# A change to a kernel

A Trainium2 kernel in raw Bass. Each change is traced through the code before it is run; then its result is given, and at the end why.

## The inputs

From the reference program:

~~~python
D_MODEL = 1024
BATCH = 1
SEQ = 1024
DEPTH = 1
DEC_BATCH = 8
DEC_SEQ = 1
PAST_LEN = 8192
PAGE_SIZE = 128
MIX_WIDTH = D_MODEL
HEAD_DIM = 64
RWKV_WIDTH = MIX_WIDTH // 2
RWKV_HEADS = RWKV_WIDTH // HEAD_DIM
RWKV_DECAY_LORA = 64
RWKV_A_LORA = 64
RWKV_GATE_LORA = 128
RWKV_GN_EPS = 64e-5
SWA_WIDTH = MIX_WIDTH - RWKV_WIDTH
SWA_HEADS = SWA_WIDTH // HEAD_DIM
SWA_KV_HEADS = 2
SWA_GROUP = SWA_HEADS // SWA_KV_HEADS
WINDOW = 128
ROPE_THETA = 10000.0
ATTN_SCALE = HEAD_DIM ** -0.5
D_FF = 2816
CONV_WIDTH = 3
NORM_EPS = 1e-6
MASK_VALUE = -1e30
RWKV_SIZES = (RWKV_WIDTH, RWKV_WIDTH, RWKV_WIDTH, RWKV_DECAY_LORA, RWKV_A_LORA, RWKV_GATE_LORA)
RWKV_COLS = sum(RWKV_SIZES)
SWA_SIZES = (SWA_WIDTH, SWA_KV_HEADS * HEAD_DIM, SWA_KV_HEADS * HEAD_DIM)
PROJ_COLS = RWKV_COLS + sum(SWA_SIZES)
kernel_name = 'hymba_rwkv7_swa_sink_convffn_step'
~~~

The reference program's inputs, by name, type and shape:

~~~text
x_prompt: float32 [1, 1024, 1024]
x_sample: float32 [8, 1, 1024]
state_rwkv_wkv: float32 [1, 8, 8, 64, 64]
state_rwkv_shift: float32 [1, 8, 1792]
cache_swa_k: float32 [1, 8, 128, 2, 64]
cache_swa_v: float32 [1, 8, 128, 2, 64]
state_ffn_conv: float32 [1, 8, 2, 5632]
c_prompt: float32 [1, 1024]
c_sample: float32 [8, 1024]
w_ada: float32 [1, 1024, 6144]
b_ada: float32 [1, 6144]
norm_pre_mix: float32 [1, 1024]
norm_post_mix: float32 [1, 1024]
norm_pre_ffn: float32 [1, 1024]
norm_post_ffn: float32 [1, 1024]
w_in: float32 [1, 1024, 2560]
rwkv_mu: float32 [1, 1792]
rwkv_w0: float32 [1, 512]
rwkv_w_up: float32 [1, 64, 512]
rwkv_a0: float32 [1, 512]
rwkv_a_up: float32 [1, 64, 512]
rwkv_g_up: float32 [1, 128, 512]
rwkv_k_k: float32 [1, 512]
rwkv_k_a: float32 [1, 512]
rwkv_r_k: float32 [1, 8, 64]
rwkv_ln_w: float32 [1, 512]
rwkv_ln_b: float32 [1, 512]
swa_sinks: float32 [1, 8]
w_out: float32 [1, 1024, 1024]
ffn_w_up: float32 [1, 1024, 5632]
ffn_conv_w: float32 [1, 3, 5632]
ffn_conv_b: float32 [1, 5632]
ffn_w_down: float32 [1, 2816, 1024]
~~~

## The kernel

This version passes the check below. Parts that the changes do not touch are left out, as marked.

~~~python
from contextlib import ExitStack
import numpy as np
import concourse.bass as bass
from concourse import mybir
F32 = mybir.dt.float32
F32R = mybir.dt.float32r
U32 = mybir.dt.uint32
BF16 = mybir.dt.bfloat16
ALU = mybir.AluOpType
ACT = mybir.ActivationFunctionType
AX = mybir.AxisListType
P = 128
# ... lines 13 to 24 left out
FC = FF // P
# ... lines 26 to 58 left out
def build_program(nc, io):
    ctx = ExitStack()
    with ctx:
# ... lines 62 to 145 left out
        (U, Z), at2 = place([("U", [P, 2, N], F32), ("Z", [P, 2, N], F32)], SQ_AT)
# ... lines 147 to 193 left out
        def slices(ap):
            return ap.rearrange("p (s t) -> p s t", s=3)
        def three(bank_set):
            return ps[:, 3 * bank_set:3 * bank_set + 3, 0:SL]
# ... lines 198 to 220 left out
        S = {}
# ... lines 222 to 314 left out
        def s(name):
            if name not in S:
                S[name] = sem(name)
            return S[name]
# ... lines 319 to 337 left out
        TAIL_ROOM = ((U, 0, 0), (U, 0, 1), (U, 0, 2), (Z, 0, 0), (Z, 0, 1), (Z, 1, 0), (Z, 1, 1), (U, 1, 0), (Z, 0, 2),
                     (Z, 1, 2), (U, 1, 1), (U, 1, 2))
# ... lines 340 to 346 left out
        WEIGHTS = ("B1", "T12", "B2", "T34")
        def product_done(n, name):
            return s("seven"), len(PRODUCTS) * (n - 2) + PRODUCTS.index(name) + 1
        def weights_low(n, name):
            return s("w7_lo"), 4 * (n - 2) + WEIGHTS.index(name) + 1
        def weights_high(n, name):
            return s("w7_hi"), 4 * (n - 2) + WEIGHTS.index(name) + 1
# ... lines 354 to 365 left out
        def convs(n):
            return s("conv_done"), 2 * n + 2
# ... lines 368 to 385 left out
        def _(sp):
# ... lines 387 to 490 left out
            def gated_out(n):
                sp.wait_ge(s("g_done"), n + 1)
# ... lines 493 to 496 left out
            sp.wait_ge(s("ffn_mm"), 3)
# ... lines 498 to 529 left out
            for q in range(3 * PAIRS):
# ... lines 531 to 533 left out
                elif q == 4:
                    sp.wait_ge(s("conv_done"), 2 * FC)
# ... lines 536 to 552 left out
        def _(pe):
# ... lines 554 to 567 left out
            def product(bank_set, w, x, x_ready=None, order=range(KD)):
                for k in order:
                    if x_ready is not None:
                        pe.wait_ge(*x_ready(k))
                    for n, (a, b) in enumerate(((0, 0), (0, 1), (1, 0))):
                        for t in range(3):
                            mm = nc.tensor.matmul(ps[:, 3 * bank_set + t, 0:SL], w[:, a, k * P:(k + 1) * P],
# ... lines 575 to 941 left out
            def out_rows(n, rows):
                bank_set = n % 2
                for k in rows:
# ... lines 945 to 948 left out
                    for term, (a, b) in enumerate(((0, 0), (0, 1), (1, 0))):
                        for t in range(3):
                            mm = nc.tensor.matmul(ps[:, 3 * bank_set + t, 0:SL], spl[:, n % 2, a, k * P:(k + 1) * P],
# ... lines 952 to 997 left out
            def first_up(t):
                for m in range(2):
# ... lines 1000 to 1003 left out
                    if t == 2:
                        mm.then_inc(s("ffn_mm"), 1)
# ... lines 1006 to 1020 left out
            for m in range(2, 4):
                pe.wait_ge(s("w3_lo"), m + 1)
                pe.wait_ge(s("up_out"), m - 1)
                product(m % 2, spl3[:, m % 3], XS[:]).then_inc(s("ffn_mm"), 1)
# ... lines 1025 to 1044 left out
            def up_pair(n):
# ... lines 1046 to 1052 left out
                if first:
                    pe.wait_ge(s("up_out"), 3)
# ... lines 1055 to 1060 left out
                if first:
                    pe.wait_ge(s("h2_lo"), 3 * KD + 9)
                    pe.wait_ge(s("up_out"), 4)
                block_product(n, "P7", 3, 0, XT3)
                pe.wait_ge(*weights_low(n, "B2"))
# ... lines 1066 to 1114 left out
        def _(act):
# ... lines 1116 to 1127 left out
            def ada_out(g, bank):
# ... lines 1129 to 1131 left out
                nc.scalar.activation(ada_row[:], ps[:, bank, :], ACT.Copy).then_inc(s("ada_row"), 1)
# ... lines 1133 to 1141 left out
            inverse_root(slices(rs[:]), three(1), eps[:, 0:1], 1.0 / D).then_inc(std_ready, 1)
            for g in range(1, ADA_A // 4):
                ada_out(g, 6 + g % 2)
            def whi(slot2, slot4):
                nc.scalar.activation(spl[:, slot2, 0], raw[:, slot4], ACT.Copy).then_inc(w_hi, 1)
# ... lines 1147 to 1149 left out
            for k in range(KD):
                act.wait_ge(h_ready, k + 1)
                nc.scalar.activation(XS[:, k, 0], xT[:, k], ACT.Copy).then_inc(h_hi, 1)
            def evac(n):
                act.wait_ge(proj_ready, n + 1)
                nc.scalar.activation(slices(PT[:, ORDER[n], PO:PW]), three(n % 2), ACT.Copy).then_inc(proj_out, 1)
# ... lines 1156 to 1169 left out
            for n in range(2):
                act.wait_ge(s("v_turns"), n + 1)
                nc.scalar.activation(VA[:, 4 * n:4 * n + 4, :], ps[:, 6 + n, :].rearrange("p (i c) -> p i c", c=P),
                                     ACT.Copy).then_inc(s("v_turned"), 1)
            act.wait_ge(s("kvrow_turned"), 1)
            nc.scalar.activation(kvrow[:], ps[0:NS, 6, 0:2 * P].rearrange("p (i c) -> p i c", c=P),
                                 ACT.Copy).then_inc(s("kvrow_ready"), 1)
# ... lines 1177 to 1184 left out
            def move(u):
# ... lines 1186 to 1190 left out
                nc.scalar.activation(PR[:, u % 2, :, kt, :],
                                     ps[:, 4:6, :].rearrange("p b (j k c) -> p (b j) k c", k=2, c=P)[:, :, kt, :],
                                     ACT.Copy).then_inc(s("probs_turned"), 1)
            def mixed_out(i):
                act.wait_ge(s("valued"), i + 1)
                nc.scalar.activation(PT[:, 14:18, PO + i * P:PO + (i + 1) * P],
                                     ps[:, 6, :].rearrange("p (j c) -> p j c", c=P),
                                     ACT.Copy).then_inc(s("mixed"), 1)
            def piece_of(piece, j, x):
# ... lines 1200 to 1203 left out
                if piece == "decay":
# ... lines 1205 to 1209 left out
                    nc.scalar.activation(slices(F0[:]), ps[:, 4:7, 0:SL], ACT.Sigmoid, bias=param("rwkv_w0", j)
# ... lines 1211 to 1213 left out
                elif piece == "rate" and x == 1:
                    nc.scalar.preload_act_table_set(SIGMOIDS)
                    act.wait_ge(*nth("p_rate", j + 1))
                    nc.scalar.activation(slices(F1[:]), ps[:, 4:7, 0:SL], ACT.Sigmoid, bias=param("rwkv_a0", j)
                                         ).then_inc(signal("sig_rate"), 1)
                    nc.scalar.preload_act_table_set(LOG_EXP)
                elif piece == "rate":
                    if j >= 1:
# ... lines 1222 to 1225 left out
                        nc.scalar.activation(slices(F1[:]), ps[:, 4:7, 0:SL], ACT.Sigmoid, bias=param("rwkv_a0", j)
# ... lines 1227 to 1237 left out
                elif piece == "floor":
                    if x != 2:
                        act.wait_ge(*nth("p_norm", j + 1))
                        nc.scalar.activation(slices(F3), ps[:, 4:7, 0:SL], ACT.Relu, bias=eps[:, 3:4]).then_inc(signal("k_floor"), 1)
# ... lines 1242 to 1261 left out
                elif piece == "values":
# ... lines 1263 to 1265 left out
                    nc.scalar.activation(vTm.rearrange("p (e z u) c -> p z e (u c)", e=2, z=2),
                                         ps[:, 4:6, :].rearrange("p z (e x) -> p z e x", e=2), ACT.Copy).then_inc(signal("v_tokens"), 1)
                elif piece == "turn_sample":
                    act.wait_ge(s("smp_turns"), 1)
                    nc.scalar.activation(SM48, ps[0:48, 6, :], ACT.Copy).then_inc(s("sm48_ready"), 1)
# ... lines 1271 to 1274 left out
                elif piece == "p1b":
                    act.wait_ge(*nth("p0_mm", n))
                    nc.scalar.activation(by_parity(bT[par][:, u]), narrow(half, 0), ACT.Copy).then_inc(signal("bt_out"), 1)
                elif piece == "p0":
                    act.wait_ge(*nth("p0_mm", n))
                    nc.scalar.activation(by_parity(VI[:, 0, u]), narrow(half, 1), ACT.Copy).then_inc(signal("at_out"), 1)
                elif piece == "p2b":
                    act.wait_ge(*nth("p2b_mm", n))
                    nc.scalar.activation(by_parity(kTm[par][:, u]), narrow(half, 0), ACT.Copy
                                         ).then_inc(signal("kt_out"), 1)
                elif piece == "W1":
                    act.wait_ge(*nth("W1_mm", n))
                    nc.scalar.activation(by_parity(VI[:, 1, u]), narrow(half, 1), ACT.Copy
# ... lines 1288 to 1294 left out
                elif piece == "X":
                    act.wait_ge(*nth("X_mm", n))
                    nc.scalar.activation(by_parity(MP[:, u]), narrow(half, 0), ACT.Copy).then_inc(signal("x_out"), 1)
                elif piece == "Q":
                    act.wait_ge(*nth("Q_mm", n))
                    nc.scalar.activation(VJ[:, :, u].rearrange("p x u c -> p u x c"), two_wide(half), ACT.Copy
                                         ).then_inc(signal("q_out"), 1)
                elif piece == "EO":
# ... lines 1303 to 1306 left out
                    nc.scalar.activation(ET[:, u], out[:, :, par], ACT.Copy).then_inc(signal("e_out"), 1)
                    o = PT[:, 8 + j, PO + half * 512:PO + half * 512 + 512].rearrange("p (u z c) -> p z u c", z=2, c=C)
                    nc.scalar.activation(o, by_parity(out[:, :, 1 - par]), ACT.Copy).then_inc(signal("o_part"), 1)
# ... lines 1310 to 1327 left out
            def sample_attention(n):
                if n == 0:
                    act.wait_ge(s("sample_att"), ATT_AT["keys_turned"])
                    nc.scalar.activation(KTs[:], ps[:, 4:6, :].rearrange("p b (i c) -> p (b i) c", c=P),
                                         ACT.Copy).then_inc(s("sample_att"), 1)
                elif n == 1:
                    act.wait_ge(s("sample_att"), ATT_AT["scored"])
                    nc.scalar.activation(sS[:].rearrange("p (b v g) -> p v b g", v=2, g=4),
                                         ps[:, 6:8, 0:32].rearrange("p v (b g) -> p v b g", g=4), ACT.Copy).then_inc(s("sample_att"), 1)
# ... lines 1337 to 1340 left out
                elif n == 3:
                    act.wait_ge(s("sample_att"), ATT_AT["probs_turned"])
                    nc.scalar.activation(sPT[:], ps[:, 7, 0:64], ACT.Copy).then_inc(s("sample_att"), 1)
                elif n == 4:
                    act.wait_ge(s("sample_att"), ATT_AT["valued"])
                    nc.scalar.activation(PT[:, 14:18, PO + T:PW], ps[:, 7, 0:32].rearrange("p (b j) -> p j b", j=4),
                                         ACT.Copy).then_inc(s("sample_att"), 1)
# ... lines 1348 to 1354 left out
            def gn_log(j):
                act.wait_ge(s("gn_var"), j + 1)
                nc.scalar.activation(slices(XG[j]), three(VAR_SET[j]), ACT.Ln, bias=eps[:, 1:2], scale=1.0 / HD
# ... lines 1358 to 1361 left out
            def mix_hi_a(k):
                if k == 4:
                    act.wait_ge(*nth("ar_out", 2 * NJ))
                nc.scalar.activation(XS[:, k, 0], PT[:, 10 + k, PO:PW], ACT.Copy).then_inc(s("mix_hi_a"), 1)
            def mix_hi_r(j):
                act.wait_ge(s("gated"), j + 1)
                nc.scalar.activation(XS[:, j, 0, 0:T], PT[:, j, PO:PO + T], ACT.Copy).then_inc(s("mix_hi_r"), 1)
            def take_out():
                act.wait_ge(s("sample_norm"), SAMPLE_AT["turned"])
                nc.scalar.activation(SGATE, ps[:, 6, NJ * NS:2 * NJ * NS].rearrange("p (j b) -> p j b", b=NS), ACT.Copy
                                     ).then_inc(s("sample_norm"), 1)
                nc.scalar.activation(SOUT, ps[:, 6, 0:NJ * NS].rearrange("p (j b) -> p j b", b=NS), ACT.Copy
# ... lines 1374 to 1384 left out
            def hi_samples():
                act.wait_ge(s("sample_norm"), SAMPLE_AT["y"])
                act.wait_ge(s("gated"), 3)
                nc.scalar.activation(XS[:, 0:NJ, 0, T:N], SCEN, ACT.Copy).then_inc(s("sample_norm"), 1)
            def whi_out(n):
                if n < 2:
# ... lines 1391 to 1393 left out
                    nc.scalar.activation(spl[:, n, 0], out_raw[:, n], ACT.Copy).then_inc(w_hi, 1)
# ... lines 1395 to 1432 left out
            for n in range(FULL):
                act.wait_ge(s("out_ready"), n + 1)
                whi_out(n + 2)
                if n >= 2:
                    act.wait_ge(s("wo_added"), n - 1)
                nc.scalar.activation(slices(sq2[:, n % 2]), three(n % 2), ACT.Square).then_inc(s("wo_sq"), 1)
            def out_square(t, n):
                act.wait_ge(s("out_third"), out_thirds(t, n))
                if t == 0:
                    act.wait_ge(s("wo_added"), n - 1)
                nc.scalar.activation(sq2[:, n % 2, THIRDS[t]], ps[:, 3 * (n % 2) + t, 0:SL], ACT.Square).then_inc(s("wo_sq"), 1)
            def out_log(t):
                act.wait_ge(s("wo_total"), t + 1)
                nc.scalar.activation(rsC[:, THIRDS[t]], ps[:, 6 + t % 2, 0:SL], ACT.Ln, bias=eps[:, 0:1], scale=1.0 / D
                                     ).then_inc(s("log1"), 1)
            def out_root(t):
                act.wait_ge(s("log1"), t + 1)
                nc.scalar.activation(rsC[:, THIRDS[t]], rsC[:, THIRDS[t]], ACT.Exp, scale=-0.5).then_inc(s("rs1"), 1)
            def x1_square(t, u):
                if u < 2:
                    act.wait_ge(s("x1_low"), t + 1)
                else:
                    act.wait_ge(s("x1_high"), HALF * t + 2 * u - 2)
                if t >= 1:
                    act.wait_ge(s("sq_summed"), of_third(t - 1, 2 * u + 1))
                nc.scalar.activation(X1a[:, 2 * u:2 * u + 2], X2[:, 2 * u:2 * u + 2, THIRDS[t]], ACT.Square
                                     ).then_inc(s("x1_sq"), 1)
            def x1_log(t):
                act.wait_ge(s("sq_summed"), of_third(t, KD - 1))
                nc.scalar.activation(ps[:, 7 - t % 2, 0:SL], ps[:, 7 - t % 2, 0:SL], ACT.Ln, bias=eps[:, 0:1], scale=1.0 / D
                                     ).then_inc(s("log2"), 1)
            def x1_root(t):
                act.wait_ge(s("log2"), t + 1)
                nc.scalar.activation(ps[:, 7 - t % 2, 0:SL], ps[:, 7 - t % 2, 0:SL], ACT.Exp, scale=-0.5).then_inc(s("rs2"), 1)
            def high_h(t, k):
                act.wait_ge(s("h2_ready"), of_third(t, k))
                nc.scalar.activation(XS[:, k, 0, THIRDS[t]], MO[:, k, THIRDS[t]], ACT.Identity, bias=mod[:, 24 + k, 0:1]
                                     ).then_inc(s("h2_hi"), 1)
            def w3(m_slot, in_count, used):
                act.wait_ge(s(f"raw3_in{m_slot}"), in_count * 16)
                if used is not None:
                    act.wait_ge(s("ffn_mm"), used)
                nc.scalar.activation(spl3[:, m_slot, 0], raw3[:, m_slot], ACT.Copy).then_inc(s("w3_hi"), 1)
            out_square(0, FULL)
            out_square(0, FULL + 1)
            out_square(1, FULL)
            out_log(0)
            out_root(0)
            out_square(1, FULL + 1)
            out_square(2, FULL)
            out_log(1)
            out_root(1)
            for u in range(4):
                x1_square(0, u)
                if u == 1:
                    out_square(2, FULL + 1)
            w3(0, 1, None)
            x1_log(0)
            out_log(2)
            x1_root(0)
            out_root(2)
            w3(1, 1, None)
            for u in range(4):
                x1_square(1, u)
            for k in range(KD):
                high_h(0, k)
                if k == 3:
                    x1_log(1)
                    x1_root(1)
                if k >= 4:
                    x1_square(2, k - 4)
            for k in range(KD):
                high_h(1, k)
                if k == 3:
                    x1_log(2)
                    x1_root(2)
            w3(2, 1, None)
            for k in range(KD):
                high_h(2, k)
            nc.scalar.preload_act_table_set(SILUS)
            def tap(chunk):
                return {"bias": col(PARAM_AT["ffn_conv_b"][0], chunk), "scale": col(PARAM_AT["ffn_conv_w"][0] + 2 * 2 * FC, chunk)}
            def evac_up(c, chunk, job, bank_set):
# ... lines 1516 to 1521 stand in the diff
                    nc.scalar.activation(dst[:, :, 0], src, ACT.Copy).then_inc(s("h2_hi"), 1)
                else:
                    for k in range(HALF):
                        nc.scalar.activation(dst[:, k, 0], src[:, k], ACT.Identity, bias=biases[k]).then_inc(s("h2_hi"), 1)
            def weights_hi(n, name):
                slot = WEIGHTS.index(name)
                if n == 2:
                    act.wait_ge(s("h2_lo"), 3 * KD + 10)
                else:
                    act.wait_ge(*product_done(n - 1, ("P2", "P5", "P3", "P4")[slot]))
                if slot in (0, 2):
                    act.wait_ge(*raw7_in(n, slot // 2))
                    src = raw7(n, slot // 2)
                else:
                    act.wait_ge(*weight_sum(n, slot + 1))
                    src = TS[:, slot - 1:slot + 1].rearrange("p i c -> p (i c)")
                nc.scalar.activation(OPS[:, slot, 0], src, ACT.Copy).then_inc(s("w7_hi"), 1)
            def block_out(n, name, dst):
                act.wait_ge(*product_done(n, name))
                nc.scalar.activation(dst, ps[:, product_bank(n, name), 0:SL], ACT.Copy).then_inc(s("block_copy"), 1)
            def scale_z(c, chunk):
                nc.scalar.activation(Z[:, c], U[:, c], ACT.Identity, **tap(chunk)).then_inc(s("z_scaled"), 1)
            def scale_za(n):
                act.wait_ge(*block_summed(n, "c21"))
                act.wait_ge(*block_copied(n, "r0"))
                act.wait_ge(s("g_out"), 16 * n)
                scale_z(0, n)
            def scale_zb(n):
                act.wait_ge(*block_summed(n, "c12"))
                act.wait_ge(*block_copied(n, "r1"))
                act.wait_ge(s("g_done"), n)
                scale_z(1, FC + n)
            def silu(n):
                act.wait_ge(s("conv_done"), 1 if n == 0 else 2 * n + 2)
                nc.scalar.activation(Z[:, 0], Z[:, 0], ACT.Silu).then_inc(s("silu_done"), 1)
            act.wait_ge(s("ffn_mm"), 1)
            w3(0, 2, 1)
            evac_up(0, 0, 1, 0)
            evac_up(1, FC, 2, 1)
            act.wait_ge(s("x1_out"), 16 * 3)
            act.wait_ge(s("h2_lo"), 3 * KD)
            act.wait_ge(s("sum_bias"), 1)
            lower, upper = MO[:, 0:HALF], MO[:, HALF:KD]
            sum_high(XT2, lower[:, :, THIRDS[0]], [mod[:, 28 + k, 0:1] for k in range(HALF)], 3)
            sum_high(XT1, upper[:, :, THIRDS[1]], [sc_mod[:, k:k + 1] for k in range(HALF)], 1)
# ... lines 1567 to 1576 stand in the diff
                if q < 4:
                    act.wait_ge(*product_done(FC - 1, ("P2", "P5", "P3", "P4")[q]))
                if q == 23:
                    act.wait_ge(*down_done(21))
                elif q >= 24:
                    act.wait_ge(*down_done(q - 2))
                elif q >= 3:
                    act.wait_ge(*down_done(q - 3))
                act.wait_ge(*down_in(q))
                if g < 2:
                    nc.scalar.activation(OPS[:, i, 0].rearrange("p (f c) -> p f c", f=2), W_RAW[q % 3][:, :, 0:HALF * P], ACT.Copy
                                         ).then_inc(s("down_hi"), 1)
                else:
                    nc.scalar.activation(OPS[:, i], W_RAW[q % 3][:], ACT.Copy).then_inc(s("down_hi"), 1)
# ... lines 1591 to 1599 stand in the diff
                silu(n - 1)
                block_out(n, "R0", U[:, 0, THIRDS[2]])
                if n < FC - 1:
                    weights_hi(n + 1, "B1")
                    weights_hi(n + 1, "T12")
                else:
                    down_high(0)
                    down_high(1)
                block_out(n, "R1", U[:, 1, THIRDS[2]])
                if n < FC - 1:
                    weights_hi(n + 1, "B2")
                scale_zb(n)
            scale_za(FC - 1)
            down_high(2)
            silu(FC - 1)
            nc.scalar.preload_act_table_set(LOG_EXP)
            def tail_root(t):
                act.wait_ge(s("sq_total"), t + 1)
                nc.scalar.activation(RS[t], ps[:, total_bank(t), 0:SL], ACT.Ln, bias=eps[:, 0:1], scale=1.0 / D
                                     ).then_inc(s("log_read"), 1)
                act.wait_ge(s("log_read"), t + 1)
                nc.scalar.activation(RS[t], RS[t], ACT.Exp, scale=-0.5).then_inc(s("std2"), 1)
            def squares(first, count):
                for n in range(first, first + count):
                    t, k = LANDED[n]
                    act.wait_ge(s("tail_out"), n + 1)
                    if n >= 12:
                        t0, k0 = LANDED[n - 12]
                        if k0 < SUMMED[t0]:
                            act.wait_ge(s("sq_added"), ADDED[t0, k0])
                        else:
                            act.wait_ge(s("sq_total"), t0 + 1)
                    nc.scalar.activation(tail_square(n), acc[:, k, THIRDS[t]], ACT.Square).then_inc(s("sq_c"), 1)
            for q in range(3, 3 * PAIRS):
                down_high(q)
                if q == PAIRS + 1:
                    act.wait_ge(s("g_out"), 16 * FC)
                    squares(0, KD)
                elif q == 2 * PAIRS:
                    squares(KD, KD)
                elif q == 2 * PAIRS + 1:
                    tail_root(0)
                    tail_root(1)
            squares(2 * KD, KD)
            tail_root(2)
        @block.gpsimd
        def _(pool):
            pool.wait_ge(proj_ready, PC)
            nc.gpsimd.memset(DW[:], 0.0).then_inc(s("d_zero"), 1)
            pool.wait_ge(s("d_zero"), 1)
            nc.gpsimd.memset(DW[:].rearrange("p r x -> p (r x)")[:, 0:BLK * BLK:BLK + 1], 1.0).then_inc(s("sets"), 1)
            nc.gpsimd.memset(keep[:], 1.0).then_inc(s("d_zero"), 1)
            pool.wait_ge(s("d_zero"), 2)
            nc.gpsimd.memset(keep[:, 0:T:C], 0.0).then_inc(s("sets"), 1)
            def small_copies(j):
                pool.wait_ge(*nth("kf", j + 1))
                pool.wait_ge(*nth("kk", j + 1))
                for n, src in ((0, F3), (2, F4(j)), (3, F1), (4, PT[:, j, PO:PW]), (5, PT[:, 8 + j, PO:PW])):
                    ins = nc.gpsimd.tensor_copy(SMP[:, j, n, :], src[:, T:N])
                ins.then_inc(s("smp_ready"), 1)
            def whole_decay(j):
                pool.wait_ge(*nth("exp_r", j + 1))
                if j >= 2:
                    pool.wait_ge(s("state_ready"), NCH * (j - 1))
                nc.gpsimd.tensor_tensor(Aff[j % 2], const("eye").unsqueeze(1).broadcast_to([P, NCH, C]),
                                        R[j % 2][:, :, C - 1:C].broadcast_to([P, NCH, C]), ALU.mult).then_inc(s("aff"), 1)
            def solve(j, part):
                for q in (2 * part + 1, 2 * part + 2):
                    x = dtmp[:, 0:q * (BLK - 1 - q)].rearrange("p (r x) -> p r x", x=q)
                    pool.wait_ge(s("d_step"), j * D_STEPS + 2 * q + 2)
                    nc.gpsimd.tensor_tensor(x, DA[:, q + 1:BLK, q:q + 1].broadcast_to([P, BLK - 1 - q, q]),
                                            DW[:, q:q + 1, 0:q].broadcast_to([P, BLK - 1 - q, q]), ALU.mult
                                            ).then_inc(s("d_step"), 1)
                    pool.wait_ge(s("d_step"), j * D_STEPS + 2 * q + 3)
                    nc.gpsimd.tensor_tensor(DW[:, q + 1:BLK, 0:q], DW[:, q + 1:BLK, 0:q], x, ALU.add
                                            ).then_inc(s("d_step"), 1)
            for j in range(-1, NJ):
                for piece, x in order(j):
                    if piece == "solve":
                        for part in range((BLK - 2) // 2):
# ... lines 1680 to 1735 left out
            def weight_sums(n):
# ... lines 1737 to 1739 left out
                if n == 2:
                    pool.wait_ge(s("ffn_mm"), 2)
# ... lines 1742 to 1778 left out
        def _(dve):
# ... lines 1780 to 1898 left out
            def piece_of(piece, j, x):
# ... lines 1900 to 1924 left out
                elif piece == "bonus":
                    dve.wait_ge(*nth("p_bonus", j + 1))
                    nc.vector.tensor_tensor(slices(k), ps[:, 4:7, 0:SL], slices(v), ALU.mult).then_inc(signal("bonus"), 1)
# ... lines 1928 to 1960 left out
                    nc.vector.tensor_tensor(MkT[:, u], two_wide(half)[:, :, 1 - par], all8(const("after")), ALU.mult
                                            ).then_inc(signal("mkt_out"), 1)
# ... lines 1963 to 2060 left out
            def centre(j):
                dve.wait_ge(s("gn_mean"), j + 1)
                nc.vector.scalar_tensor_tensor(slices(PT[:, j, PO:PW]), three(j % 2), -1.0 / HD,
                                               slices(PT[:, 8 + j, PO:PW]), ALU.mult, ALU.add).then_inc(s("centred"), 1)
# ... lines 2065 to 2071 left out
            def gated(j):
# ... lines 2073 to 2076 left out
                else:
                    Y = PT[:, j, PO:PW]
                    nc.vector.tensor_tensor(slices(Y), three(j % 2), slices(Y), ALU.mult).then_inc(s("gated"), 1)
# ... lines 2080 to 2156 left out
            for n in range(FULL):
                low_out(n + 2)
                dve.wait_ge(s("wo_sq"), n + 1)
                link(nc.vector.tensor_scalar(slices(MO[:, n]), three(n % 2), gate[:, 0, n, 0:1], None, ALU.mult))
# ... lines 2161 to 2194 left out
                dve.wait_ge(s("rs2"), t + 1)
                if t == 2:
                    mo = MO[:, :, T:N]
                    dve.wait_ge(s("x1_low"), 3)
                    dve.wait_ge(s("x1_high"), 3 * HALF)
                    link(nc.vector.tensor_tensor(mo, X2[:, :, T:N], over_rows(rs2, w, SL), ALU.mult))
                    link(nc.vector.tensor_tensor(mo, mo, gs2[:, :, 1:9], ALU.mult))
                    link(nc.vector.tensor_tensor(mo, mo, mod[:, 24:32, 1:9], ALU.add))
                for k in range(KD):
                    if k == 0:
                        dve.wait_ge(s("x1_low"), t + 1)
                    elif k >= HALF:
                        dve.wait_ge(s("x1_high"), HALF * t + k - HALF + 1)
                    own = slice(t * SL, t * SL + w)
                    nc.vector.scalar_tensor_tensor(MO[:, k, own], X2[:, k, own], gs2[:, k, 0:1], rs2[:, 0:w], ALU.mult, ALU.mult
                                                   ).then_inc(s("h2_ready"), 1)
                    if k >= 1:
                        low_h(t, k - 1)
                low_h(t, KD - 1)
            out_gated(0, FULL)
            out_gated(0, FULL + 1)
            out_gated(1, FULL)
            scaled(0)
            out_gated(1, FULL + 1)
            out_gated(2, FULL)
            scaled(1)
            out_gated(2, FULL + 1)
            low3(0, 1)
            scaled(2)
            low3(1, 2)
            normed(0)
            normed(1)
            low3(2, 3)
            normed(2)
            nc.vector.tensor_tensor(sc_mod[:], mod[:, 24:28, 0], mod[:, 28:32, 0], ALU.add).then_inc(s("sum_bias"), 1)
            dve.wait_ge(s("sum_bias"), 1)
            dve.wait_ge(s("h2_lo"), 3 * KD)
            dve.wait_ge(s("conv_in"), 16)
            def taps(n):
                a = PARAM_AT["ffn_conv_w"][0] + n * 2 * FC
                return par[:, a:a + 2 * FC].unsqueeze(2).broadcast_to([P, 2 * FC, NS])
            cu = ftail[:, :, 0:NS]
            link(nc.vector.tensor_tensor(conv_add[:], conv_st[:, 0], taps(0), ALU.mult))
            link(nc.vector.tensor_tensor(cu, conv_st[:, 1], taps(1), ALU.mult))
            link(nc.vector.tensor_tensor(conv_add[:], conv_add[:], cu, ALU.add))
            def conv(c, chunk, ready, count):
                dve.wait_ge(s(ready), count)
                z, u = Z[:, c], U[:, c]
                for n in (1, 0):
                    d = CW - 1 - n
                    a = PARAM_AT["ffn_conv_w"][0] + n * 2 * FC
                    link(nc.vector.scalar_tensor_tensor(z[:, d:T], u[:, 0:T - d], col(a, chunk), z[:, d:T],
                                                        ALU.mult, ALU.add))
                link(nc.vector.tensor_copy(at_chunk(ftail, chunk), u[:, T - 2:N]))
                nc.vector.tensor_tensor(z[:, T:N], z[:, T:N], at_chunk(conv_add, chunk), ALU.add
                                        ).then_inc(s("conv_done"), 1)
            def gated_up(n):
                dve.wait_ge(s("silu_done"), n + 1)
                dve.wait_ge(*convs(n))
                nc.vector.tensor_tensor(Z[:, 0], Z[:, 0], Z[:, 1], ALU.mult).then_inc(s("g_done"), 1)
            def sum_low(dst, src, biases, at):
                for k in range(HALF) if biases is not None else ():
                    dve.wait_ge(s("h2_hi"), 3 * KD + at + k + 1)
                    nc.vector.scalar_tensor_tensor(dst[:, k, 1], src[:, k], biases[k], dst[:, k, 0].bitcast(F32), ALU.add, ALU.subtract
                                                   ).then_inc(s("h2_lo"), 1)
                if biases is None:
                    dve.wait_ge(s("h2_hi"), 3 * KD + at + 1)
                    nc.vector.tensor_tensor(dst[:, :, 1], src, dst[:, :, 0].bitcast(F32), ALU.subtract).then_inc(s("h2_lo"), 1)
            def weights_lo(n, name):
                slot = WEIGHTS.index(name)
                dve.wait_ge(*weights_high(n, name))
                src = raw7(n, slot // 2) if slot in (0, 2) else TS[:, slot - 1:slot + 1].rearrange("p i c -> p (i c)")
                nc.vector.tensor_tensor(OPS[:, slot, 1], src, OPS[:, slot, 0].bitcast(F32), ALU.subtract).then_inc(s("w7_lo"), 1)
            def block_in(n, name, dst, x):
                dve.wait_ge(*product_done(n, name))
                nc.vector.tensor_tensor(dst, ps[:, product_bank(n, name), 0:SL], x[:], ALU.add).then_inc(s("block_sum"), 1)
            low3(0, 4)
            conv(0, 0, "up_out", 1)
            lower, upper = MO[:, 0:HALF], MO[:, HALF:KD]
            sum_low(XT2, lower[:, :, THIRDS[0]], [mod[:, 28 + k, 0:1] for k in range(HALF)], 0)
# ... lines 2275 to 2285 stand in the diff
                x = G_SPLIT[q % 3]
                dve.wait_ge(s("down_hi"), 2 * q + 1)
                if g < 2:
                    nc.vector.tensor_tensor(OPS[:, i, 1].rearrange("p (f c) -> p f c", f=2), W_RAW[q % 3][:, :, 0:HALF * P],
                                            OPS[:, i, 0].bitcast(F32).rearrange("p (f c) -> p f c", f=2), ALU.subtract
                                            ).then_inc(s("down_lo"), 1)
                else:
                    nc.vector.tensor_tensor(OPS[:, i + 1], W_RAW[q % 3][:], OPS[:, i].bitcast(F32), ALU.subtract
                                            ).then_inc(s("down_lo"), 1)
                dve.wait_ge(s("down_hi"), 2 * q + 2)
                nc.vector.tensor_tensor(x[:, 0:w, 1], G_RAW[q % 3][:, 0:w], x[:, 0:w, 0].bitcast(F32), ALU.subtract
                                        ).then_inc(s("down_lo"), 1)
            def last_block(n):
                dve.wait_ge(*block_summed(n, "u3"))
                block_in(n, "P4", U[:, 0, THIRDS[1]], u3)
# ... lines 2301 to 2313 stand in the diff
                if n < FC - 1:
                    weights_lo(n + 1, "B1")
                dve.wait_ge(*block_summed(n, "u2"))
                block_in(n, "P5", u4[:], u2)
                if n < FC - 1:
                    weights_lo(n + 1, "T12")
                else:
                    down_low(0)
                block_in(n, "P7", u3[:], u2)
                dve.wait_ge(*block_summed(n, "u3"))
                block_in(n, "P5", U[:, 1, THIRDS[1]], u3)
                if n == FC - 1:
                    down_low(1)
                dve.wait_ge(*block_summed(n, "u4"))
                block_in(n, "P3", U[:, 1, THIRDS[0]], u4)
# ... lines 2329 to 2336 stand in the diff
                for n in range(first, first + count):
                    t, k = LANDED[n]
                    dve.wait_ge(s("tail_mm"), n + 1)
                    nc.vector.tensor_copy(acc[:, k, THIRDS[t]], ps[:, BANKS[n % KD], 0:SL]).then_inc(s("tail_out"), 1)
            def tail_samples():
                out, x1 = acc[:, :, T:N], X1[2][:, :, T - 2 * SL:SL]
                link(nc.vector.tensor_tensor(out, out, over_rows(RS[2], T - 2 * SL, SL), ALU.mult))
                link(nc.vector.tensor_tensor(out, out, gate[:, 1, :, 1:9], ALU.mult))
                link(nc.vector.tensor_tensor(out, out, x1, ALU.add))
            def tail_norm(t, k):
                w = min(SL, T - t * SL)
                y = acc[:, k, t * SL:t * SL + w]
                if k == 0:
                    dve.wait_ge(s("std2"), t + 1)
                    dve.wait_ge(s("x1_in"), 16 * 3)
                    if t == 2:
                        tail_samples()
                if sums_on_pool(t, k):
                    nc.vector.scalar_tensor_tensor(y, y, gate[:, 1, k, 0:1], RS[t][:, 0:w], ALU.mult, ALU.mult
                                                   ).then_inc(s("y_scaled"), 1)
                else:
                    scaled = ps[:, BANKS[sums_before(t, k, False) % 2], 0:w]
                    link(nc.vector.scalar_tensor_tensor(scaled, y, gate[:, 1, k, 0:1], RS[t][:, 0:w], ALU.mult, ALU.mult))
                    nc.vector.tensor_tensor(y, scaled, X1[t][:, k, 0:w], ALU.add).then_inc(s("y_ready"), 1)
            for q in range(3, 3 * PAIRS):
                down_low(q)
                if q == PAIRS + 1:
                    land(0, KD)
                elif q == 2 * PAIRS:
                    land(KD, KD)
                elif q >= 2 * PAIRS + 3:
                    for x in TAIL[2 * (q - 25):2 * (q - 25) + 2]:
                        tail_norm(*x)
            land(2 * KD, KD)
            for x in TAIL[2 * KD:]:
                tail_norm(*x)
def _consts():
    i = np.arange(P)
    c = {}
    c["ident"] = np.eye(P)
    c["pick9"] = (i[:, None] % 32 == np.arange(9)[None, :])
    c["headsum"] = (i[:, None] // HD == i[None, :] // HD)
    c["ones"] = np.ones((P, P))
    t = np.arange(C)
    c["beyond"] = (i % C // BLK)[:, None] < t[None, :] // BLK
    c["side"] = np.stack([i % C < C // 2, i % C >= C // 2], 1)
    c["half"] = np.stack([i % 32 < BLK, i % 32 >= BLK], 1)
    c["after"] = (i % C)[:, None] < t[None, :]
    c["upto"] = (i % C)[:, None] <= t[None, :]
    c["eye"] = (i % C)[:, None] == t[None, :]
    k = np.arange(2 * P)[None, :]
    c["window"] = np.where((k <= i[:, None] + P) & (k > i[:, None]), 0.0, MASKED)
    out = np.concatenate([np.asarray(c[n], np.float32).reshape(P, w) for n, w in CONSTS], 1)
    low = np.arange(BLK)[:, None] > np.arange(BLK)[None, :]
    return out, np.ascontiguousarray(np.broadcast_to(low, (P, BLK, BLK))).astype(np.uint32)
def _rope(past):
    pos = np.concatenate([np.arange(T), np.full(NS, past)]).astype(np.float32)
    half = HD // 2
    inv = (10000.0 ** (-np.arange(half) / half)).astype(np.float32)
    ang = (pos[:, None] * inv[None, :]).astype(np.float32)
    cos, sin = np.cos(ang.astype(np.float64)).T, np.sin(ang.astype(np.float64)).T
    d = np.arange(P)
    sign = np.where(d % HD < half, -1.0, 1.0)[:, None]
    return np.stack([cos[d % half], sin[d % half] * sign], 1).astype(np.float32)
def _features(a):
    a = np.asarray(a)
    return np.moveaxis(a.reshape(a.shape[:-1] + (-1, P)), -1, 0)
def _tiles(w):
    k, n = w.shape[0] // P, w.shape[1] // P
    return np.ascontiguousarray(w.reshape(k, P, n, P).transpose(2, 1, 0, 3)).reshape(n, P, k * P)
def host_arrays(v):
    v = {k: np.asarray(a) for k, a in v.items()}
    a = {}
    x = np.concatenate([v["x_prompt"][0], v["x_sample"][:, 0]], 0)
    a["xT"] = np.ascontiguousarray(_features(x).transpose(0, 2, 1))
    c = np.concatenate([v["c_prompt"], v["c_sample"]], 0)
    a["cT"] = np.ascontiguousarray(_features(c).transpose(0, 2, 1))
    a["ada"] = np.ascontiguousarray(v["w_ada"][0].reshape(4, 2, P, 12, 512).transpose(3, 0, 2, 1, 4)).reshape(48, P, D)
    pair = np.concatenate([np.r_[j * HD:(j + 1) * HD, (4 + j) * HD:(5 + j) * HD] for j in range(4)])
    q0 = RC * P
# ... lines 2417 to 2474 left out
~~~

## The check

Each version is built for the chip and then run in the instruction-level simulator with its race detector on. The run must end, and the outputs must be finite and agree with the reference within bounds. A version can fail by a data race, a semaphore race, a deadlock, NaN or inf, wrong values, a read of memory that it has not written, or a refusal by the build. The simulator fills memory that was never written with NaN and refuses most reads of bytes that still belong to an earlier tile. The race detector takes semaphore waits and drains, with what follows from them, as order. Queue order serves between TensorE's matmuls and transposes, except in the row-tile case below; on another engine it does not order a compute instruction's write after an earlier compute instruction's read, whatever the distance. It also counts as data races, when nothing orders them, two engines on one PSUM bank and 32-partition quadrant, reads included; two matmuls from different row tiles of one tiling mode into one bank and quadrant; and two Pool instructions in which different Q7 cores both read or both write the same 16 partitions, the cores being counted from each operand's start partition. A wait on an engine's compute instruction covers its earlier compute instructions. Most reads of SBUF or PSUM bytes last written under another tensor's name are refused, padding included.

## Change 1, to the kernel above

~~~diff
--- before.py
+++ after.py
@@ -1516,6 +1516,10 @@
                 act.wait_ge(s("ffn_mm"), job)
                 nc.scalar.activation(slices(U[:, c]), three(bank_set), ACT.Copy)
                 nc.scalar.activation(slices(Z[:, c]), three(bank_set), ACT.Identity, **tap(chunk)).then_inc(s("up_out"), 1)
+            def copy_up(c, job, bank_set):
+                act.wait_ge(s("ffn_mm"), job)
+                act.wait_ge(s("conv_done"), c + 1)
+                nc.scalar.activation(slices(U[:, c]), three(bank_set), ACT.Copy).then_inc(s("up_out"), 1)
             def sum_high(dst, src, biases, first):
                 act.wait_ge(s("s_sum"), first)
                 if biases is None:
@@ -1567,10 +1571,16 @@
             sum_high(XT3, lower[:, :, THIRDS[1]], None, 2)
             sum_high(XT4, upper[:, :, THIRDS[0]], None, 4)
             silu(0)
-            for name in WEIGHTS[:3]:
+            copy_up(0, 3, 0)
+            for name in WEIGHTS[:2]:
                 weights_hi(2, name)
+            copy_up(1, 4, 1)
+            weights_hi(2, "B2")
             act.wait_ge(s("g_out"), 16)
-            evac_up(0, 1, 3, 0)
+            act.wait_ge(s("up_out"), 4)
+            scale_z(0, 1)
+            act.wait_ge(s("g_done"), 1)
+            scale_z(1, FC + 1)
             def down_high(q):
                 g = q // PAIRS
                 i, w = down_slot(q), 4 if g < 2 else 2
@@ -1591,9 +1601,7 @@
                 act.wait_ge(*gates_in(q))
                 nc.scalar.activation(G_SPLIT[q % 3][:, 0:w, 0], G_RAW[q % 3][:, 0:w], ACT.Copy).then_inc(s("down_hi"), 1)
             for n in range(2, FC):
-                if n == 2:
-                    evac_up(1, FC + 1, 4, 1)
-                else:
+                if n > 2:
                     scale_za(n - 1)
                 block_out(n, "P1", p1[:])
                 weights_hi(n, "T34")
@@ -2275,11 +2283,12 @@
             sum_low(XT1, upper[:, :, THIRDS[1]], [sc_mod[:, k:k + 1] for k in range(HALF)], 4)
             sum_low(XT3, lower[:, :, THIRDS[1]], None, 8)
             sum_low(XT4, upper[:, :, THIRDS[0]], None, 9)
+            for name in WEIGHTS[:2]:
+                weights_lo(2, name)
             conv(1, FC, "up_out", 2)
             gated_up(0)
-            for name in WEIGHTS[:3]:
-                weights_lo(2, name)
-            conv(0, 1, "up_out", 3)
+            weights_lo(2, "B2")
+            conv(0, 1, "z_scaled", 1)
             def down_low(q):
                 g = q // PAIRS
                 i, w = down_slot(q), 4 if g < 2 else 2
@@ -2301,13 +2310,13 @@
             for n in range(2, FC):
                 if n > 2:
                     last_block(n - 1)
-                    conv(1, FC + n - 1, "z_scaled", 2 * n - 5)
+                    conv(1, FC + n - 1, "z_scaled", 2 * n - 3)
                 dve.wait_ge(*block_copied(n, "p1"))
                 block_in(n, "P6", u2[:], p1)
                 if n > 2:
-                    conv(0, n - 1, "z_scaled", 2 * n - 4)
+                    conv(0, n - 1, "z_scaled", 2 * n - 2)
                 else:
-                    conv(1, FC + 1, "up_out", 4)
+                    conv(1, FC + 1, "z_scaled", 2)
                 weights_lo(n, "T34")
                 gated_up(n - 1)
                 block_in(n, "P2", U[:, 0, THIRDS[0]], p1)
@@ -2329,8 +2338,8 @@
                 if n < FC - 1:
                     weights_lo(n + 1, "B2")
             last_block(FC - 1)
-            conv(1, 2 * FC - 1, "z_scaled", 2 * FC - 5)
-            conv(0, FC - 1, "z_scaled", 2 * FC - 4)
+            conv(1, 2 * FC - 1, "z_scaled", 2 * FC - 3)
+            conv(0, FC - 1, "z_scaled", 2 * FC - 2)
             down_low(2)
             gated_up(FC - 1)
             def land(first, count):
~~~

### Trace

1. The diff, in order.
 - Hunk 1 (ACT) adds `copy_up(c, job, bank_set)`: waits `ffn_mm`, `conv_done` >= c+1, copies `three(bank_set)` to `U[:, c]`, increments `up_out`.
 - Hunk 2 (ACT): `copy_up(0, 3, 0)` after `silu(0)`; B1 and T12 of block 2; `copy_up(1, 4, 1)`; B2; waits on `g_out` 16, `up_out` 4; `scale_z(0, 1)`; wait on `g_done` 1; `scale_z(1, FC + 1)`. It drops `evac_up(0, 1, 3, 0)`.
 - Hunk 3 (ACT) drops `evac_up(1, FC + 1, 4, 1)` at n == 2.
 - Hunk 4 (DVE) moves `weights_lo` B1 and T12 before `conv(1, FC, "up_out", 2)`; B2 stays after `gated_up(0)`; chunk 1's conv waits on `z_scaled` 1.
 - Hunks 5 and 6 (DVE) shift the `z_scaled` counts by 2 and move the conv of FC+1 to `z_scaled` 2.

2. `up_out` totals. Old: four `evac_up` calls, one increment each. New: `evac_up(0, 0, 1, 0)` gives 1, `evac_up(1, FC, 2, 1)` gives 2, the two `copy_up` give 3 and 4. PE waits on `m - 1` = 1 and 2 for m = 2, 3, then on 3 and 4 in `up_pair`. All come from ACT in order, and each number still means the same bank set has been read: 3 frees banks 0-2, 4 frees banks 3-5. The counts hold.

3. Does `copy_up(0)` overwrite `U[:, 0]` while DVE reads it? Its readers are the two taps and the `ftail` copy in `conv(0, 0)`, whose last instruction does `.then_inc(s("conv_done"), 1)`. That is the first increment, and `conv_done` >= 1 is awaited; a wait covers DVE's earlier instructions. For `copy_up(1)`, the second conv on DVE is `conv(1, FC)`, giving 2, and c+1 = 2. Both are ordered, including the write in `evac_up`'s unsignalled first activation, which lies before `up_out` and so before the conv.

4. Do the `scale_z` calls see complete operands? `scale_z` reads `U[:, c]`, written by ACT itself. `act.wait_ge(s("up_out"), 4)` covers both copies, so the read after write does not rest on queue order. `Z[:, 0]` was last touched by `silu(0)`, `gated_up(0)` and the gate store; `g_out` 16 covers the store, which follows `sp.wait_ge(s("g_done"), n + 1)`. The store itself is in left-out lines, but its count of 16 per block is what `scale_za` also uses. The Trainium skill's DMA page says only the full 16 means all data landed, and a second store needs `g_done` 2, which needs these very writes. `Z[:, 1]` was read by `gated_up(0)`, closed by `g_done` 1. No race here.

5. The values. `evac_up` computed Z as `ACT.Identity` of the PSUM with `tap(chunk)`. The new route does so from `U`, declared F32, the Copy of the same fp32 banks. `tap(1)` and `tap(FC + 1)` match the convs' chunks 1 and FC+1. The value is unchanged.

6. The `z_scaled` counts. ACT order is now `scale_z(0,1)` 1, `scale_z(1,FC+1)` 2, `scale_zb(2)` 3, `scale_za(2)` 4, `scale_zb(3)` 5, `scale_za(3)` 6. At n = 3 DVE waits 2·3-3 = 3 for c = 1, chunk FC+2, and 2·3-2 = 4 for c = 0, chunk 2. At n = 10: 17 and 18; `scale_zb(9)` is 2·9-1 = 17. At the end: 2·FC-3 is `scale_zb(FC - 1)`, 2·FC-2 is the closing `scale_za(FC - 1)`. They agree.

7. Circular waits in the opening. ACT reaches `silu(0)` after `conv(0, 0)`. `copy_up(0)` needs `ffn_mm` 3, from product m = 2, which needs `up_out` 1 and `w3_lo` 3. B1 needs `h2_lo` 3·KD+10: DVE's `sum_low` calls give 4+4+1+1 = 10, all before its moved `weights_lo`. ACT then does B1 and T12 without needing a lo. DVE does both lo pieces, then `conv(1, FC)` (`up_out` 2 is long met), so `conv_done` reaches 2. `copy_up(1)` needs that and `ffn_mm` 4, whose product waits on `up_out` 2 and `w3_lo` 4 from `low3(0, 4)`, before `conv(0, 0)`. ACT's B2 follows while DVE runs `gated_up(0)`, with `silu_done` 1 already set. `g_out` 16 follows. DVE's B2 lo needs ACT's B2, which comes before the `g_out` wait. Among printed lines there is no cycle.

8. A new dependency remains: `gated_up(0)` now comes after B1 and T12 low parts, hence after `raw7_in(2, 0)` and Pool's weight sum. Could SP load those bytes only after `gated_out(0)`? The call order is left out (493 to 496). What is printed is `sp.wait_ge(s("ffn_mm"), 3)` just after that definition and Pool's `ffn_mm` 2 for n == 2, and neither depends on `g_done`. This stays the one open spot; no printed line forms the cycle.

9. Loop n = 2. ACT goes to `block_out(2, "P1", p1[:])`, needing PE's P1; PE has `up_out` 3 and 4 earlier than before, and B1 low. `up_pair`'s P7 goes to bank 3 after `up_out` 4, so `copy_up(1)` has finished with banks 3-5. Products between the waits on 3 and 4 are left out in part, but the old `evac_up(1, FC + 1)` read those same banks in the same interval. DVE's P6 input precedes `conv(1, FC + 1)`, which now needs only `z_scaled` 2, already issued. `silu(1)` waits `conv_done` 4: `conv(0, 1)` gives 3, `conv(1, FC + 1)` gives 4. That meets it.

10. `U` is refilled in block 2: `block_in(2, "P2", U[:, 0, THIRDS[0]])` on DVE follows both `z_scaled` waits, so ACT's reads of U are done. DVE's own earlier reads of U in the conv lie before `gated_up(1)`, which waits on `convs(1)` = 4 and so orders them. ACT's `block_out(2, "R0", ...)` follows `silu(1)`'s `conv_done` 4. Both writers are covered.

11. Do the moved `weights_lo` writes lose a protection? They used to follow `conv(1, FC)`, so `up_out` 2. Now they wait on `w7_hi`, whose ACT instructions follow `copy_up(0)` and so `ffn_mm` 3 as well as `up_out` 2. That order is stronger towards PE. WEIGHTS order is kept on both engines, so `w7_hi` and `w7_lo` 1, 2, 3 keep their meaning. Only ACT increments `up_out` and `z_scaled` in printed lines, leaving no semaphore race to find. Operands are plain fp32 ACT copies from PSUM to SBUF, and the Trainium skill's PSUM page lets ScalarE read any dtype there. No space is added.

12. Weighing: every count, ownership of U and Z, and engine order agree. The riskiest new access is `copy_up(1)` overwriting `U[:, 1]`, closed by `act.wait_ge(s("conv_done"), c + 1)`; behind it stands the unseen SP order of block 2's loads, where a deadlock would be the form of failure. The forecast is a pass.

Verdict before the run: it passes the check (chance of passing: 83 in 100).

### Result

The version passed the check. It also gave the right result on a Trainium2 chip.

## Why change 1 passed

A near version failed with a data race:

~~~text
RaceCondition: Single-core race (core 0)
READ(U_122) without proper synchronization with prior op WRITE(U_122) which is Activation instruction #436, but this READ is only synchronized with Activation instructions through #435.
Prior Instruction I-12029 : ACT Activation wait:S[conv_done]>=2 out=[dt.float32@U_122_set+1032:[[2064, 128], [1, 1032]]] in=[dt.float32@ps_set+1536:[[4096, 128], [512, 3], [1, 344]], 0, 1, 0] func=ActivationFunctionType.Copy  update:S[up_out]++1
[cut]
~~~

From that version to this one:

~~~diff
--- before.py
+++ after.py
@@ -1578,4 +1578,5 @@
             weights_hi(2, "B2")
             act.wait_ge(s("g_out"), 16)
+            act.wait_ge(s("up_out"), 4)
             scale_z(0, 1)
             act.wait_ge(s("g_done"), 1)
~~~

The weak place is a read after write inside one engine. `copy_up(1, 4, 1)` writes `U[:, 1]`, and a few instructions later on the same queue `scale_z(1, FC + 1)` reads it. `act.wait_ge(s("up_out"), 4)` keeps this right: the fourth `up_out` increment is that copy's own.

The near version lacks only that line. Its message names the prior write: an Activation Copy waiting on `conv_done` 2, storing at `U_122` offset 1032 and incrementing `up_out`. That is `copy_up(1, 4, 1)`, #436. The reader is cut off; likely it is `scale_z(1, FC + 1)`.

"Only through #435" fits the code. `g_done` 1 follows DVE's `weights_lo` of T12, which waited for ACT's T12 copy, likely #435. The T12 copy comes after `copy_up(0, 3, 0)`, and `conv_done` 2, which `copy_up(1, 4, 1)` awaits, follows the same `weights_lo`, so `scale_z(0, 1)` is ordered either way, but nothing reached the second copy.

In the old kernel `evac_up` took Z straight from PSUM, so no ACT instruction read U for chunks 1 and FC+1. The deciding rule, that ACT's queue order does not order this read after the write, comes from the message. The Trainium skill's VectorE page measures stale same-engine reads on that engine, and for a ScalarE accumulator output used as the next scale. The near version on a chip: not run.

The trace in hindsight. The forecast was right. Step 4 decided it: it took the U read as a read after write that queue order does not cover and closed it with `up_out` 4. Recounted: `up_out` ends at 4, `h2_lo` gains 4+4+1+1 = 10, and with FC = 22 the last `z_scaled` counts are 41 and 42, as step 6 requires.

Step 12 ranked the overwrite in `copy_up(1)` above the read that the near version broke. Step 8 left SP's load order open, in left-out lines; the pass settles that no deadlock forms in this run. Step 9 took `block_product`'s 3 as a bank, though its definition is left out, and leaned on unseen products.

To carry over. When a ScalarE step that read PSUM is changed to read an SBUF copy written just before on the same engine, check for a wait that covers that copy's own increment. A wait reached through another engine may cover only earlier copies.
